# A change to a kernel

A Trainium2 kernel in raw Bass. Each change is traced through the code before it is run; then its result is given, and at the end why.

## The inputs

From the reference program:

~~~python
D_MODEL = 1024
BATCH = 1
SEQ = 128
DEPTH = 4
DEC_BATCH = 1
DEC_SEQ = 256
PAST_LEN = 128
GRID_W = 64
N_MIXERS = 3
N_LAYERS_DA = (DEPTH + 2) // 3
N_LAYERS_RWKV = (DEPTH + 1) // 3
N_LAYERS_SWA = DEPTH // 3
Q_BLOCK = 128
ROPE_BASE = 10000.0
NORM_EPS = 1e-6
D_FF = 4 * D_MODEL
NEG_INF = -1e30
DA_HEAD_DIM = 64
DA_HEADS = D_MODEL // (2 * DA_HEAD_DIM)
RWKV_HEAD = 64
RWKV_HEADS = D_MODEL // RWKV_HEAD
RWKV_DECAY_LORA = 64
RWKV_ICLR_LORA = 64
RWKV_GATE_LORA = 128
RWKV_GN_EPS = 64e-5
SWA_HEAD_DIM = 64
SWA_HEADS = D_MODEL // SWA_HEAD_DIM
SWA_KV_HEADS = SWA_HEADS // 4
SWA_GROUP = SWA_HEADS // SWA_KV_HEADS
WINDOW = 128
kernel_name = 'hybrid_diffusion_prefix_trunk_step'
f32 = jnp.float32
~~~

The reference program's inputs, by name, type and shape:

~~~text
x_prompt: float32 [1, 128, 1024]
x_sample: float32 [1, 256, 1024]
cache_da_k: float32 [1, 2, 128, 8, 128]
cache_da_v: float32 [1, 2, 128, 8, 128]
state_rwkv: float32 [1, 1, 2, 16, 64, 64]
cache_swa_k: float32 [1, 1, 128, 4, 64]
cache_swa_v: float32 [1, 1, 128, 4, 64]
c: float32 [1, 1024]
c_ctx: float32 [1024]
ada_w: float32 [4, 1024, 6144]
ada_b: float32 [4, 6144]
mlp_w1: float32 [4, 1024, 4096]
mlp_w2: float32 [4, 4096, 1024]
da_wqkv: float32 [2, 1024, 3072]
da_q_norm: float32 [2, 64]
da_k_norm: float32 [2, 64]
da_lambda: float32 [2, 4, 64]
da_subln: float32 [2, 128]
da_wo: float32 [2, 1024, 1024]
rwkv_mu: float32 [1, 6, 1024]
rwkv_wrkv: float32 [1, 3, 1024, 1024]
rwkv_w0: float32 [1, 2, 1024]
rwkv_w1: float32 [1, 2, 1024, 64]
rwkv_w2: float32 [1, 2, 64, 1024]
rwkv_a0: float32 [1, 2, 1024]
rwkv_a1: float32 [1, 2, 1024, 64]
rwkv_a2: float32 [1, 2, 64, 1024]
rwkv_g1: float32 [1, 1024, 128]
rwkv_g2: float32 [1, 128, 1024]
rwkv_k_k: float32 [1, 1024]
rwkv_k_a: float32 [1, 1024]
rwkv_r_k: float32 [1, 16, 64]
rwkv_ln_w: float32 [1, 1024]
rwkv_ln_b: float32 [1, 1024]
rwkv_wo: float32 [1, 1024, 1024]
swa_wqkv: float32 [1, 1024, 1536]
swa_q_norm: float32 [1, 64]
swa_k_norm: float32 [1, 64]
swa_sink: float32 [1, 16]
swa_wo: float32 [1, 1024, 1024]
~~~

## The kernel

This version passes the check below. Parts that the changes do not touch are left out, as marked.

~~~python
import math
from contextlib import ExitStack
import numpy as np
# ... lines 4 to 9 stand in the diff
P = 128
D = 1024
KT = D // P
CTX, LAT, PAST = 128, 256, 128
TOK = CTX + LAT
TT = TOK // P
DEPTH = 4
FF = 4 * D
FT = FF // P
HD = 64
GRID_W = 64
CH = 64
NCH = TOK // CH
LEVELS = 6
# ... lines 24 to 27 left out
SCALE = HD ** -0.5
GROUPS = ((0, slice(0, CTX)), (1, slice(CTX, TOK)))
SLAB = 256
SLOTS = 4
ADA_SLOTS = 3
ADA_UNITS = 6 * D // SLAB
CONST_COLS = {}
# ... lines 35 to 41 stand in the diff
def constants():
    c = np.zeros((P, CONST_N), np.float32)
# ... lines 44 to 66 left out
    first, levels, causal = np.zeros((P, 2, 64)), np.zeros((P, 2, LEVELS, 64)), np.zeros((P, 2, 2, 64))
    for z in range(2):
# ... lines 69 to 73 left out
        causal[:, z, 0] = row < col
        causal[:, z, 1] = row <= col
# ... lines 76 to 81 stand in the diff
    return c
def over(ap, n):
    return ap.unsqueeze(1).to_broadcast([ap.shape[0], n, ap.shape[1]])
def build(nc, I, O):
    ctx = ExitStack()
    with ctx:
        def sb(name, *shape):
            return ctx.enter_context(nc.sbuf_tensor(name, [P, *shape], F32))
        sems = {}
        def sem(name):
            if name not in sems:
                sems[name] = ctx.enter_context(nc.semaphore(name))
            return sems[name]
        const = sb("const", CONST_N)
        K = {n: const[:, s] for n, s in CONST_COLS.items()}
        band = K["band"].rearrange("p (b t) -> p b t", b=2)
        first = K["first"].rearrange("p (z t) -> p z t", z=2)
        levels = K["levels"].rearrange("p (z n t) -> p z n t", z=2, n=LEVELS)
        causal = K["causal"].rearrange("p (z t) -> p z t", z=2)
        xT = sb("xT", KT, TOK)
        hT = sb("hT", KT, TOK)
        slab = sb("slab", SLOTS, KT, SLAB)
        ada_slab = sb("ada_slab", ADA_SLOTS, KT, SLAB)
        mod = sb("mod", DEPTH, 48, 2)
        ada_b = sb("ada_b", DEPTH * 48)
        cond = sb("cond", KT, 2)
        rstd = sb("rstd", TOK)
# ... lines 109 to 123 stand in the diff
                self.at += n
                assert self.at <= self.of.shape[1], self.at
# ... lines 126 to 131 left out
        def base(name):
            return count.get(name, 0)
        def add(**kw):
            for k, v in kw.items():
                count[k] = count.get(k, 0) + v
        class Link:
            def __init__(self, eng, name, start=None):
                self.eng, self.name, self.sem, self.n = eng, name, sem(name), 0
                self.start = base(name) if start is None else start
            def __call__(self, ins):
                self.n += 1
                ins.then_inc(self.sem, 1)
                self.eng.wait_ge(self.sem, self.start + self.n)
            def close(self):
                add(**{self.name: self.n})
        def alone(eng):
            eng.wait_ge(sem("const_in"), 16)
        def start_at(eng, name, value):
            if not (isinstance(value, int) and value <= 0):
                eng.wait_ge(sem(name), value)
# ... lines 152 to 158 stand in the diff
            phases[name] = (len(run_after), len(runs), src)
            for r in runs:
                run_after.append((run_after[-1] if run_after else 0) + r)
        def cols(w, at):
            return w.rearrange("(k p) n -> p k n", p=P)[:, :, bass.ds(at, SLAB)]
        def load_unit(sp, name, u):
            start, _, src = phases[name]
            g = start + u
            if g >= SLOTS:
                sp.wait_ge(run_done, run_after[g - SLOTS])
            sp.dma_start(slab[:, g % SLOTS], src(u)).then_inc(slab_ready[g % SLOTS], 16)
# ... lines 170 to 173 left out
        def load_first(sp, following):
            if following:
                for u in range(min(SLOTS, phases[following][1])):
# ... lines 177 to 214 stand in the diff
                nc.scalar.activation(hT[:, k], xT[:, k], ACT.Square).then_inc(sem("sq_ready"), 1)
            act.wait_ge(sem("sum_done"), base("sum_done") + 1)
            nc.scalar.activation(rstd[:, :], bank(7, TOK), ACT.Sqrt, scale=1.0 / D, bias=K["eps"])\
                .then_inc(sem("std_ready"), 1)
            for k in range(KT):
                act.wait_ge(sem("xn_ready"), b + k + 1)
                for g, t in GROUPS:
                    ins = nc.scalar.activation(out(k, g), hT[:, k, t], ACT.Identity,
# ... lines 223 to 228 stand in the diff
                mm = nc.tensor.matmul(bank(7, TOK), K["ones"], hT[:, k], start=k == 0, stop=k == KT - 1)
            mm.then_inc(sem("sum_done"), 1)
        def norm_dve(dve, link):
            dve.wait_ge(sem("std_ready"), base("sum_done") + 1)
            link(nc.vector.reciprocal(rstd[:, :], rstd[:, :]))
            for k in range(KT):
                nc.vector.tensor_tensor(hT[:, k], xT[:, k], rstd[:, :], ALU.mult).then_inc(sem("xn_ready"), 1)
        def norm_counts():
            add(sq_ready=KT, sum_done=1)
        def in_place(k, g):
            return hT[:, k, GROUPS[g][1]]
        def has_h(pe, k):
            pe.wait_ge(sem("h_ready"), base("sq_ready") + k + 1)
        def flat(ap):
            return ap.rearrange("p a b -> p (a b)")
        def residual(layer, half, n, acc):
            for g, t in GROUPS:
                gate = flat(mod[:, layer, bass.ds(n + (3 * half + 2) * KT, 1), g:g + 1])
                x = flat(xT[:, bass.ds(n, 1), t])
                ins = nc.vector.scalar_tensor_tensor(x, acc[:, t], gate, x, ALU.mult, ALU.add)
# ... lines 249 to 260 stand in the diff
            ab = row(I["ada_b"].rearrange("l n -> (l n)"))
            loads = [(rows[0:96, 0], ab[0:96]), (rows[0:96, 1], ab[96:192])]
# ... lines 263 to 281 left out
            x_loads = [(xtok[:, 0], I["x_prompt"][0])] + [
                (xtok[:, 1 + t], I["x_sample"][0, t * P:(t + 1) * P]) for t in range(2)]
            with nc.Block() as block:
# ... lines 285 to 293 stand in the diff
                    for dst, s in loads:
                        act.dma_start(dst, s).then_inc(sem("rows_in"), 16)
                    for dst, s in x_loads:
                        act.dma_start(dst, s).then_inc(sem("x_in"), 16)
                    act.wait_ge(sem("rows_done"), 4)
                    nc.scalar.activation(sg[:, :], bank(3, 24)[:, 0:16], ACT.Sigmoid).then_inc(sem("sig_cond"), 1)
                    for j in range(2):
# ... lines 301 to 306 stand in the diff
                    pe.wait_ge(sem("rows_in"), 16 * len(loads))
                    for i, n in enumerate(n_rows):
                        nc.tensor.transpose(bank(i, n), rows[0:n, i], K["ident"][0:n, 0:n])\
                            .then_inc(sem("rows_done"), 1)
                    pe.wait_ge(sem("x_in"), 16 * TT)
                    for k in range(KT):
                        if k >= 2:
                            pe.wait_ge(sem("x_taken"), k - 1)
                        for t in range(TT):
# ... lines 316 to 327 stand in the diff
                    dve.wait_ge(sem("rows_done"), 4)
                    nc.vector.tensor_copy(ada_b[:, 0:96], bank(0, 96))
                    nc.vector.tensor_copy(ada_b[:, 96:192], bank(1, 96))
                    link(nc.vector.tensor_copy(vecs[:, :], bank(2, 120)))
                    dve.wait_ge(sem("sig_cond"), 1)
                    link(nc.vector.tensor_copy(small[:, :], bank(3, 24)[:, 16:24]))
                    nc.vector.tensor_tensor(cond[:, :, :].rearrange("p k g -> p g k"),
# ... lines 335 to 340 stand in the diff
                    for j in range(2):
                        s = small[:, 6 + j:7 + j]
                        link(nc.vector.tensor_scalar(s, s, 1.0 - lambda_init(3 * j), None, ALU.mult))
                    for j in range(2):
                        for m in range(2):
                            link(nc.vector.tensor_tensor(lam_in[:, j, 2 * m], lam_in[:, j, 2 * m],
                                                         lam_in[:, j, 2 * m + 1], ALU.mult))
                            nc.vector.tensor_reduce(lam[:, 4 * j + m:4 * j + m + 1], lam_in[:, j, 2 * m], AX_X,
                                                    ALU.add).then_inc(sem("lam_dots"), 1)
                        dve.wait_ge(sem("lam_exps"), j + 1)
# ... lines 351 to 467 stand in the diff
            start, n, _ = phases[name]
            for u in range(n):
                has_slab(pe, start + u)
                for j in range(2):
# ... lines 472 to 478 left out
                    mm.then_inc(run_done, 1)
        def wo_dve(dve, name, layer):
            runs = run_after[phases[name][0] - 1]
            for g in range(KT):
                dve.wait_ge(run_done, runs + g + 1)
                residual(layer, 0, g, bank(g % 2, TOK)).then_inc(acc_taken, 1)
# ... lines 485 to 525 left out
                                         bias=K["eps"]).then_inc(sem("head_std"), 1)
# ... lines 527 to 560 left out
        def turn_keys_pe(pe, kc, k, n, before):
# ... lines 562 to 564 left out
            pe.wait_ge(sem("head_std"), base("head_sq") + before)
# ... lines 566 to 570 left out
        def turn_keys_act(act, k, kout, n):
            b = base("keys_turned")
            for i in range(2):
                act.wait_ge(sem("keys_turned"), b + i + 1)
                for q in range(0, n, 4):
                    m = min(4, n - q)
                    src = bank((6, 2)[i] + q // 4, m, P)
                    dst = k[:, q:q + m, TOK:TOK + PAST] if i == 0 else \
                        kout[:, q * P:(q + m) * P].rearrange("p (c t) -> p c t", c=m)
                    ins = nc.scalar.activation(dst, src, ACT.Copy)
            ins.then_inc(sem("kout_ready"), 1)
        def da_phases(layer):
# ... lines 583 to 591 stand in the diff
            probs, pr, prT = c(2, 2, TOK), c(2, TOK), c(2, TOK)
            neg, total, inv = c(2, 4), c(2, 2), c(2, 2)
# ... lines 594 to 597 left out
            def dst(n):
# ... lines 599 to 602 left out
            with nc.Block() as block:
                @block.sync
                def _(sp):
                    load_phase(sp, name, f"wo{layer}")
                    sp.wait_ge(sem("kout_ready"), base("kout_ready") + 1)
                    sp.dma_start(O["new_da_k"][0, j].rearrange("t h d -> t (h d)"), kout).then_inc(sem("kv_stored"), 16)
                    sp.dma_start(O["new_da_v"][0, j].rearrange("t h d -> t (h d)"), v[:, 0])\
                        .then_inc(sem("kv_stored"), 16)
                @block.tensor
                def _(pe):
                    norm_pe(pe)
                    qk_pe(pe, start, n_tiles, dst, ws)
                    v_pe(pe, start, v_units, n_tiles)
                    turn_keys_pe(pe, kc, k, KT, n_tiles)
# ... lines 617 to 626 left out
                def _(dve):
                    link = Link(dve, "dve_step")
                    norm_dve(dve, link)
                    qk_dve(dve, link, n_tiles, dst, gain, ws)
                    link.close()
# ... lines 632 to 722 left out
            with nc.Block() as block:
                @block.sync
                def _(sp):
                    load_phase(sp, f"wo{layer}", following)
# ... lines 727 to 735 left out
                def _(act):
                    for h in range(KT):
                        nc.scalar.activation(hT[:, h], o[:, h], ACT.Square).then_inc(sem("o_sq"), 1)
                    for h in range(KT):
                        act.wait_ge(sem("o_sum"), sb_ + h + 1)
                        start_at(act, "o_norm", sb_ + h - 1)
                        nc.scalar.activation(ws["rinv"][:, h % 2], bank(2 + h % 2, TOK), ACT.Sqrt, scale=1.0 / P,
                                             bias=K["eps"]).then_inc(sem("o_std"), 1)
# ... lines 744 to 753 left out
            add(o_sq=KT, acc_taken=KT)
            stored["kv_stored"] = base("kv_stored")
# ... lines 756 to 763 stand in the diff
            kc, kout = c(KV), c(KV)
            probs, prT = c(2, 2, TOK), c(2, 2, TOK)
# ... lines 766 to 771 left out
            def dst(n):
# ... lines 773 to 776 left out
            with nc.Block() as block:
                @block.sync
                def _(sp):
                    load_phase(sp, name, f"wo{layer}")
                    sp.wait_ge(sem("kout_ready"), base("kout_ready") + 1)
# ... lines 782 to 925 left out
                def _(sp):
                    load_phase(sp, f"wo{layer}", following)
                @block.tensor
                def _(pe):
                    wo_pe(pe, f"wo{layer}", o, lambda k: None)
                @block.vector
                def _(dve):
                    wo_dve(dve, f"wo{layer}", layer)
# ... lines 934 to 940 left out
        def step_loads(sp, j, stage_in):
            if j == 0:
                sp.wait_ge(run_done, run_after[phases["wo1"][0] - 1])
# ... lines 944 to 947 left out
            for i, w in enumerate((I["rwkv_w2"][0].rearrange("z r d -> (z r) d"),
                                   I["rwkv_a2"][0].rearrange("z r d -> (z r) d"), I["rwkv_g2"][0])):
                sp.dma_start(slab[:, 3, i, 0:P], w[:, bass.ds(j * P, P)]).then_inc(sem("l_in"), 16)
# ... lines 951 to 954 left out
            for z in range(2):
                for hh in range(2):
                    r = slice(64 * hh, 64 * hh + 64)
                    sp.dma_start(stage_in[r, z, r], flat3(I["state_rwkv"][0, 0, z, bass.ds(j * 2 + hh, 1)]))\
# ... lines 959 to 966 stand in the diff
            shared = c.at
            PAD = TOK + 4
            hP, mixed, delta, w_mid = c(KT, PAD), c(2, 3, TOK), c(2, TOK), c(3, KT, P)
            PADS = (0, CTX + 2)
            with nc.Block() as block:
                @block.gpsimd
                def _(pool):
                    for at in (0, CTX + 1, CTX + 2, PAD - 1):
                        ins = nc.gpsimd.memset(hP[:, :, at:at + 1], 0.0)
                    ins.then_inc(sem("pads_zero"), 1)
                    nc.gpsimd.memset(stage_in, 0.0).then_inc(sem("stage_zero"), 1)
                    nc.gpsimd.memset(S, 0.0)
                @block.scalar
                def _(act):
# ... lines 981 to 988 left out
                    for i, f in enumerate((ACT.Tanh, ACT.Copy, ACT.Sigmoid)):
                        ins = nc.scalar.activation(mids[:, i], bank(2 + i, TOK), f)
# ... lines 991 to 997 left out
                        dve.wait_ge(sem("h_ready"), base("sq_ready") + k + 1)
# ... lines 999 to 1032 left out
                def _(sp):
                    step_loads(sp, 0, stage_in)
# ... lines 1035 to 1060 left out
                def __init__(self, eng, j):
                    self.eng, self.j, self.made = eng, j, {}
# ... lines 1063 to 1068 left out
                def link(self, name, ins):
                    self.inc(name, ins)
                    self.wait(name, self.made[name])
                def close(self):
                    for n, m in self.made.items():
                        assert m == PER[n], (n, m, PER[n])
# ... lines 1075 to 1085 left out
                def _(sp):
                    sp.wait_ge(sem("proj"), PER["proj"])
                    for j in range(1, KT):
                        step_loads(sp, j, stage_in)
                    sp.wait_ge(sem("proj"), KT * PER["proj"])
                    load_first(sp, f"wo{layer}")
# ... lines 1092 to 1375 left out
                        def link(ins):
                            st.link("dstep", ins)
# ... lines 1378 to 1462 left out
            with nc.Block() as block:
                @block.sync
                def _(sp):
                    load_phase(sp, f"wo{layer}", following)
                @block.tensor
                def _(pe):
                    wo_pe(pe, f"wo{layer}", hT, lambda k: None)
                @block.vector
# ... lines 1471 to 1478 stand in the diff
                def _(pe):
                    for t in range(TT):
# ... lines 1481 to 1489 left out
                def _(dve):
                    for n in range(2 * TT):
                        dve.wait_ge(sem("y_turned"), n + 1)
                        nc.vector.tensor_copy(ytok[:, n // 2, (n % 2) * 512:(n % 2 + 1) * 512], bank(n % 2, 512))\
                            .then_inc(sem("y_taken"), 1)
                @block.sync
                def _(sp):
                    for t in range(TT):
                        sp.wait_ge(sem("y_taken"), 2 * (t + 1))
                        dst = O["y_prompt"][0] if t == 0 else O["y_sample"][0, (t - 1) * P:t * P]
                        sp.dma_start(dst, ytok[:, t]).then_inc(sem("out"), 16)
                    sp.wait_ge(sem("out"), 16 * TT)
                    for n, v in stored.items():
                        sp.wait_ge(sem(n), v)
        stored = {}
# ... lines 1505 to 1516 stand in the diff
          "swa_q_norm swa_k_norm swa_sink swa_wo").split()
OUTPUTS = {"y_prompt": (1, CTX, D), "y_sample": (1, LAT, D), "new_da_k": (1, 2, CTX, 8, P), "new_da_v": (1, 2, CTX, 8, P),
           "new_state_rwkv": (1, 1, 2, 16, HD, HD), "new_swa_k": (1, 1, CTX, 4, HD), "new_swa_v": (1, 1, CTX, 4, HD)}
def kernel(**inputs):
# ... lines 1521 to 1525 left out
    I = {n[3:]: nc.dram_tensor(n, a.shape, mybir.dt.from_np(a.dtype), kind="ExternalInput").ap()
         for n, a in arrays.items()}
    O = {n: nc.dram_tensor(f"out_{n}", s, F32, kind="ExternalOutput").ap() for n, s in OUTPUTS.items()}
# ... lines 1529 to 1531 left out
~~~

## The check

Each version is built for the chip and then run in the instruction-level simulator with its race detector on. The run must end, and the outputs must be finite and agree with the reference within bounds. A version can fail by a data race, a semaphore race, a deadlock, NaN or inf, wrong values, a read of memory that it has not written, or a refusal by the build. The simulator fills memory that was never written with NaN and refuses most reads of bytes that still belong to an earlier tile. The race detector takes semaphore waits and drains, with what follows from them, as order. Queue order serves between TensorE's matmuls and transposes, except in the row-tile case below; on another engine it does not order a compute instruction's write after an earlier compute instruction's read, whatever the distance. It also counts as data races, when nothing orders them, two engines on one PSUM bank and 32-partition quadrant, reads included; two matmuls from different row tiles of one tiling mode into one bank and quadrant; and two Pool instructions in which different Q7 cores both read or both write the same 16 partitions, the cores being counted from each operand's start partition. A wait on an engine's compute instruction covers its earlier compute instructions. Most reads of SBUF or PSUM bytes last written under another tensor's name are refused, padding included.

## Change 1, to the kernel above

~~~diff
--- before.py
+++ after.py
@@ -4,6 +4,7 @@
 import concourse.bass as bass
 from concourse import mybir
 F32 = mybir.dt.float32
+F32R = mybir.dt.float32r
 ACT = mybir.ActivationFunctionType
 ALU = mybir.AluOpType
 AX_X = mybir.AxisListType.X
@@ -35,7 +36,7 @@
 _at = 0
 for _name, _n in (("ident", P), ("blocks", P), ("ones", P), ("swap32", P), ("swap64", P), ("cos", LAT), ("sin", LAT),
                   ("band", 2 * TOK), ("eye64", 64), ("first", 2 * 64), ("levels", 2 * LEVELS * 64),
-                  ("causal", 2 * 128), ("restart", TOK), ("eps", 1), ("gn_eps", 1)):
+                  ("causal", 2 * 128), ("add_parts", 12), ("restart", TOK), ("eps", 1), ("gn_eps", 1)):
     CONST_COLS[_name] = slice(_at, _at + _n)
     _at += _n
 CONST_N = _at
@@ -76,6 +77,7 @@
     c[:, CONST_COLS["first"]] = first.reshape(P, -1)
     c[:, CONST_COLS["levels"]] = levels.reshape(P, -1)
     c[:, CONST_COLS["causal"]] = causal.reshape(P, -1)
+    c[:, CONST_COLS["add_parts"]] = (p < 24) & (p // 4 == q[:, :12] // 2) & (p % 2 == q[:, :12] % 2)
     c[:, CONST_COLS["restart"]] = (np.arange(TOK) % CH != 0)[None, :]
     c[:, CONST_COLS["eps"]] = EPS
     c[:, CONST_COLS["gn_eps"]] = GN_EPS
@@ -109,15 +111,15 @@
         small = sb("small", 8)
         vecs = sb("vecs", 120)
         lam = sb("lam", 8)
-        arena = sb("arena", 27900)
+        ROOM = 27900
         psum = ctx.enter_context(nc.psum_tensor("psum", [P, 8, 512], F32))
         def bank(b, *shape):
             n = int(np.prod(shape))
             v = psum[:, b, 0:n]
             return v if len(shape) == 1 else v.rearrange("p (a b) -> p a b", a=shape[0])
         class Carve:
-            def __init__(self, of=None):
-                self.at, self.of = 0, arena[:, :] if of is None else of
+            def __init__(self, of):
+                self.at, self.of = 0, of
             def __call__(self, *shape):
                 n = int(np.prod(shape))
                 v = self.of[:, self.at:self.at + n]
@@ -152,7 +154,7 @@
                 if not isinstance(value, int):
                     alone(eng)
         slab_ready = [sem(f"slab_ready{s}") for s in range(SLOTS)]
-        run_done, acc_taken = sem("run_done"), sem("acc_taken")
+        run_done, acc_taken, split_ready = sem("run_done"), sem("acc_taken"), sem("split_ready")
         run_after = []
         phases = {}
         def phase(name, runs, src):
@@ -177,38 +179,49 @@
                     load_unit(sp, following, u)
         def has_slab(pe, u, it=0):
             pe.wait_ge(slab_ready[u % SLOTS], 16 * (u // SLOTS + 1) + it * 16)
-        ADA_STEPS = ADA_UNITS // ADA_SLOTS
-        def ada_load(sp, layer, it):
-            for s in range(ADA_SLOTS):
-                a = layer * ADA_STEPS + it
-                start_at(sp, "ada_used", (a - 1) * ADA_SLOTS + (s + 1))
-                sp.dma_start(ada_slab[:, s], cols(I["ada_w"][layer], (it * ADA_SLOTS + s) * SLAB))\
-                    .then_inc(sem(f"ada_ready{s}"), 16)
-        def ada_products(pe, layer, it, s):
-            a = layer * ADA_STEPS + it
-            pe.wait_ge(sem(f"ada_ready{s}"), (a + 1) * 16)
-            if s == 0:
-                start_at(pe, "mod_step", a)
-            for j in range(2):
-                at = 2 * (2 * s + j)
-                for k in range(KT):
-                    mm = nc.tensor.matmul(psum[:, 6, at:at + 2], ada_slab[:, s, k, j * P:(j + 1) * P], cond[:, k, :],
-                                          start=k == 0, stop=k == KT - 1)
-            mm.then_inc(sem("ada_used"), 1)
+        ADA_GROUP = 6
+        ADA_GROUPS = ADA_UNITS // ADA_GROUP
+        PAD4 = 4 * (ADA_GROUP - 1)
+        CONDW = 2 * PAD4 + 4
+        def window(cw, k, s):
+            return cw[:, k, PAD4 - 4 * s:PAD4 - 4 * s + 4 * ADA_GROUP]
+        def ada_load(sp, layer, it, s):
+            start_at(sp, "ada_free", layer * ADA_UNITS + s + 1 - ADA_SLOTS + it * ADA_GROUP)
+            sp.dma_start(ada_slab[:, s % ADA_SLOTS], cols(I["ada_w"][layer], (it * ADA_GROUP + s) * SLAB))\
+                .then_inc(sem(f"ada_ready{s % ADA_SLOTS}"), 16)
+        def ada_ready(eng, layer, it, s):
+            loads = (layer * ADA_UNITS + s) // ADA_SLOTS + 1
+            eng.wait_ge(sem(f"ada_ready{s % ADA_SLOTS}"), loads * 16 + it * (16 * ADA_GROUP // ADA_SLOTS))
+        def ada_rows(act, layer, it, done, first, rows):
+            act.wait_ge(sem(done), first + it * ADA_GROUP)
+            nc.scalar.activation(rows[0:4 * ADA_GROUP, :], psum[0:4 * ADA_GROUP, 6, 0:SLAB], ACT.Copy)\
+                .then_inc(sem("rows_ready"), 1)
+        def mod_cols(h):
+            return psum[:, 7, 2 * ADA_GROUP * h:2 * ADA_GROUP * (h + 1)]
+        def ada_turn(pe, layer, it, rows):
+            g = layer * ADA_GROUPS + it
+            pe.wait_ge(sem("rows_ready"), g + 1)
+            start_at(pe, "mod_step", g)
+            for h in range(2):
+                mm = nc.tensor.matmul(mod_cols(h), rows[0:4 * ADA_GROUP, h * P:(h + 1) * P],
+                                      K["add_parts"][0:4 * ADA_GROUP], start=True, stop=True)
+            mm.then_inc(sem("rows_turned"), 1)
         def ada_take(dve, layer, it):
-            a = layer * ADA_STEPS + it
-            dve.wait_ge(sem("ada_used"), (a + 1) * ADA_SLOTS)
-            n = 2 * ADA_SLOTS
-            nc.vector.tensor_tensor(
-                mod[:, layer, bass.ds(it * n, n), :], bank(6, n, 2),
-                ada_b[:, bass.ds(it * n + layer * 48, n)].unsqueeze(2).to_broadcast([P, n, 2]),
-                ALU.add).then_inc(sem("mod_step"), 1)
+            g = layer * ADA_GROUPS + it
+            dve.wait_ge(sem("rows_turned"), g + 1)
+            n = 2 * ADA_GROUP
+            dst = mod[:, layer, bass.ds(it * n, n), :].rearrange("p (s h) g -> p h s g", h=2)
+            b = ada_b[:, bass.ds(it * n + layer * 48, n)].rearrange("p (s h) -> p h s", h=2)
+            for h in range(2):
+                ins = nc.vector.tensor_tensor(dst[:, h], mod_cols(h).rearrange("p (s g) -> p s g", g=2),
+                                              b[:, h].unsqueeze(2).to_broadcast([P, ADA_GROUP, 2]), ALU.add)
+            ins.then_inc(sem("mod_step"), 1)
         def ada_scale(dve, layer):
-            dve.wait_ge(sem("mod_step"), (layer + 1) * ADA_STEPS)
+            dve.wait_ge(sem("mod_step"), (layer + 1) * ADA_GROUPS)
             for c in (1, 4):
                 m = mod[:, layer, c * KT:(c + 1) * KT, :]
                 nc.vector.tensor_scalar(m, m, 1.0, None, ALU.add).then_inc(sem("mod_ready"), 1)
-        def norm_act(act, layer, half, out):
+        def norm_act(act, layer, half, out, upper=None):
             b = base("sq_ready")
             act.wait_ge(sem("mod_ready"), 2 * (layer + 1))
             for k in range(KT):
@@ -223,6 +236,12 @@
                                                scale=mod[:, layer, (3 * half + 1) * KT + k, g:g + 1],
                                                bias=mod[:, layer, 3 * half * KT + k, g:g + 1])
                 ins.then_inc(sem("h_ready"), 1)
+                if upper is not None and k >= 1:
+                    act.wait_ge(sem("h_ready"), b + k)
+                    nc.scalar.activation(upper[:, 0, k - 1], hT[:, k - 1], ACT.Copy).then_inc(sem("h_hi"), 1)
+            if upper is not None:
+                act.wait_ge(sem("h_ready"), b + KT)
+                nc.scalar.activation(upper[:, 0, KT - 1], hT[:, KT - 1], ACT.Copy).then_inc(sem("h_hi"), 1)
         def norm_pe(pe):
             for k in range(KT):
                 pe.wait_ge(sem("sq_ready"), base("sq_ready") + k + 1)
@@ -249,12 +268,13 @@
             return ins
         def lambda_init(i):
             return 0.8 - 0.6 * math.exp(-0.3 * i)
-        def setup(following):
-            carve = Carve()
+        def setup(following, room):
+            carve = Carve(room)
             xtok = carve(TT, D)
             rows = carve(4, P)
             lam_in = carve(2, 4, HD)
             sg = carve(16)
+            cond_pad, mod_rows = carve(KT, CONDW), carve(SLAB)
             n_rows = (96, 96, 120, 24)
             def row(v):
                 return v.rearrange("(r p) -> r p", p=P)
@@ -285,9 +305,11 @@
                 @block.sync
                 def _(sp):
                     sp.dma_start(const[:, :], I["consts"]).then_inc(sem("const_in"), 16)
-                    ada_load(sp, 0, 0)
-                    with sp.Fori(1, ADA_STEPS) as it:
-                        ada_load(sp, 0, it)
+                    for s in range(ADA_GROUP):
+                        ada_load(sp, 0, 0, s)
+                    with sp.Fori(1, ADA_GROUPS) as it:
+                        for s in range(ADA_GROUP):
+                            ada_load(sp, 0, it, s)
                     load_first(sp, following)
                 @block.scalar
                 def _(act):
@@ -301,6 +323,12 @@
                         act.wait_ge(sem("lam_dots"), 2 * (j + 1))
                         nc.scalar.activation(lam[:, 4 * j:4 * j + 2], lam[:, 4 * j:4 * j + 2], ACT.Exp)\
                             .then_inc(sem("lam_exps"), 1)
+                    with act.Fori(0, ADA_GROUPS) as it:
+                        ada_rows(act, 0, it, "ada_free", ADA_GROUP, mod_rows)
+                @block.gpsimd
+                def _(pool):
+                    nc.gpsimd.memset(mod_rows, 0.0).then_inc(sem("ada_mult"), 1)
+                    nc.gpsimd.memset(cond_pad, 0.0).then_inc(sem("pad_zero"), 1)
                 @block.tensor
                 def _(pe):
                     pe.wait_ge(sem("const_in"), 16)
@@ -316,12 +344,19 @@
                             mm = nc.tensor.transpose(bank(4 + k % 2, TT, P)[:, t], xtok[:, t, k * P:(k + 1) * P],
                                                      K["ident"])
                         mm.then_inc(sem("x_turned"), 1)
-                    pe.wait_ge(sem("cond_ready"), 1)
-                    for s in range(ADA_SLOTS):
-                        ada_products(pe, 0, 0, s)
-                    with pe.Fori(1, ADA_STEPS) as it:
-                        for s in range(ADA_SLOTS):
-                            ada_products(pe, 0, it, s)
+                    pe.wait_ge(sem("cond_ready"), 2)
+                    def group(it):
+                        for s in range(ADA_GROUP):
+                            ada_ready(pe, 0, it, s)
+                            for k in range(KT):
+                                mm = nc.tensor.matmul(psum[0:4 * ADA_GROUP, 6, 0:SLAB], window(cond_pad, k, s),
+                                                      ada_slab[:, s % ADA_SLOTS, k], start=s == 0 and k == 0,
+                                                      stop=s == ADA_GROUP - 1 and k == KT - 1)
+                            mm.then_inc(sem("ada_free"), 1)
+                        ada_turn(pe, 0, it, mod_rows)
+                    group(0)
+                    with pe.Fori(1, ADA_GROUPS) as it:
+                        group(it)
                 @block.vector
                 def _(dve):
                     link = Link(dve, "dve_step")
@@ -335,6 +370,9 @@
                                             bank(3, 24)[:, 0:16].rearrange("p (g k) -> p g k", g=2),
                                             sg.rearrange("p (g k) -> p g k", g=2), ALU.mult)\
                         .then_inc(sem("cond_ready"), 1)
+                    dve.wait_ge(sem("cond_ready"), 1)
+                    dve.wait_ge(sem("pad_zero"), 1)
+                    nc.vector.tensor_copy(cond_pad[:, :, PAD4:PAD4 + 2], cond[:, :, :]).then_inc(sem("cond_ready"), 1)
                     for k in range(KT):
                         dve.wait_ge(sem("x_turned"), k + 1)
                         nc.vector.tensor_copy(xT[:, k], bank(4 + k % 2, TOK)).then_inc(sem("x_taken"), 1)
@@ -351,117 +389,189 @@
                         link(nc.vector.tensor_scalar(lam[:, 4 * j + 2:4 * j + 3], lam[:, 4 * j:4 * j + 1],
                                                      lam[:, 4 * j + 1:4 * j + 2], lambda_init(3 * j),
                                                      ALU.subtract, ALU.add))
-                    ada_take(dve, 0, 0)
-                    with dve.Fori(1, ADA_STEPS) as it:
+                    with dve.Fori(0, ADA_GROUPS) as it:
                         ada_take(dve, 0, it)
                     ada_scale(dve, 0)
                     link.close()
-        UP_STEPS, DOWN_STEPS = FF // SLAB // SLOTS, D // SLAB
+        QUARTERS, UNITS = 4, 2 * SLOTS
         def mlp_phases(layer):
-            w2 = I["mlp_w2"][layer].rearrange("(g k p) n -> g p k n", g=SLOTS, p=P)
-            phase(f"up{layer}", [2] * (FF // SLAB), lambda u: cols(I["mlp_w1"][layer], u * SLAB))
-            phase(f"down{layer}", [2] * (SLOTS * DOWN_STEPS),
-                  lambda u: w2[u % SLOTS, :, :, (u // SLOTS) * SLAB:(u // SLOTS + 1) * SLAB])
+            def src(u):
+                q, r = divmod(u, UNITS)
+                return mlp_slab(layer, q, r)
+            phase(f"mlp{layer}", [2] * (QUARTERS * UNITS), src)
+        def mlp_slab(layer, q, r):
+            if r < SLOTS:
+                return cols(I["mlp_w1"][layer], (q * SLOTS + r) * SLAB)
+            w2 = I["mlp_w2"][layer].rearrange("(k p) n -> p k n", p=P)
+            return w2[:, bass.ds(q * KT, KT), (r - SLOTS) * SLAB:(r - SLOTS + 1) * SLAB]
         def mlp(layer, following):
-            carve = Carve()
-            hid = carve(FT, TOK)
             more = layer + 1 < DEPTH
-            up, down = phases[f"up{layer}"][0], phases[f"down{layer}"][0]
-            w2 = I["mlp_w2"][layer].rearrange("(g k p) n -> g p k n", g=SLOTS, p=P)
-            runs = run_after[up - 1]
-            runs_down = run_after[down - 1]
-            taken, hid_base = base("acc_taken"), base("hid_ready")
-            def tile(n):
-                return flat(hid[:, bass.ds(n, 1), :])
-            with nc.Block() as block:
-                @block.sync
-                def _(sp):
-                    if more:
-                        ada_load(sp, layer + 1, 0)
-                    with sp.Fori(1, UP_STEPS) as i:
-                        for s in range(SLOTS):
-                            sp.wait_ge(run_done, runs + (i - 1) * 2 * SLOTS + 2 * (s + 1))
-                            alone(sp)
-                            sp.dma_start(slab[:, (up + s) % SLOTS], cols(I["mlp_w1"][layer], (i * SLOTS + s) * SLAB))\
-                                .then_inc(slab_ready[(up + s) % SLOTS], 16)
+            L = layer + 1
+            start = phases[f"mlp{layer}"][0]
+            runs = run_after[start - 1]
+            taken, up_taken, sb, hb = base("acc_taken"), base("up_taken"), base("split_ready"), base("hid_ready")
+            LAST = QUARTERS - 1
+            ada_base = (L - 1) * ADA_UNITS
+            with nc.sbuf_tensor(f"parts{layer}", [P, 4 * KT * TOK + 6 * KT * SLAB + KT * CONDW], F32R) as parts, \
+                    nc.sbuf_tensor(f"room_mlp{layer}", [P, SLAB + 4 * TOK], F32) as room:
+                c = Carve(parts[:, :])
+                h, hid = c(2, KT, TOK), c(2, KT, TOK)
+                r = Carve(room[:, :])
+                mod_rows, square = r(SLAB), r(4, TOK)
+                w, aw, cw = c(2, 2, KT, SLAB), c(2, KT, SLAB), c(KT, CONDW)
+                with nc.Block() as block:
+                    @block.sync
+                    def _(sp):
+                        def quarter(i, last):
+                            for r in range(UNITS):
+                                if not (last and r >= SLOTS):
+                                    sp.wait_ge(split_ready, sb + r + 1 + i * UNITS)
+                                    if not last:
+                                        alone(sp)
+                                    q, n = divmod(r + SLOTS, UNITS)
+                                    slot = (start + r) % SLOTS
+                                    sp.dma_start(slab[:, slot], mlp_slab(layer, i + q, n)).then_inc(slab_ready[slot], 16)
+                                if more and r < ADA_GROUP:
+                                    ada_load(sp, L, i, r)
+                        with sp.Fori(0, LAST) as i:
+                            quarter(i, False)
+                        quarter(LAST, True)
+                        load_first(sp, following)
+                    @block.tensor
+                    def _(pe):
+                        def product(out, x, y, first, last):
+                            for n, (a, b) in enumerate(((0, 0), (0, 1), (1, 0))):
+                                mm = nc.tensor.matmul(out, x(a), y(b), start=first and n == 0, stop=last and n == 2)
+                            return mm
+                        def quarter(i):
+                            for r in range(UNITS):
+                                pe.wait_ge(split_ready, sb + r + 1 + i * UNITS)
+                                for j in range(2):
+                                    n = (2 * r + j) % KT
+                                    if (n >= 2) == (r < SLOTS):
+                                        pe.wait_ge(sem("up_taken"), up_taken + (n - 1 if r < SLOTS else n + 7) + i * KT)
+                                    else:
+                                        pe.wait_ge(acc_taken, taken + n - 1 + i * KT)
+                                    for k in range(KT):
+                                        if r == SLOTS and j == 0:
+                                            pe.wait_ge(sem("hid_ready"), hb + k + 1 + i * KT)
+                                        mm = product(bank(j, TOK), lambda a: w[:, r % 2, a, k, j * P:(j + 1) * P],
+                                                     lambda b: (h if r < SLOTS else hid)[:, b, k], k == 0, k == KT - 1)
+                                    mm.then_inc(run_done, 1)
+                                if more and 1 <= r <= ADA_GROUP:
+                                    s = r - 1
+                                    pe.wait_ge(sem("ada_free"), L * ADA_UNITS + s + 1 + i * ADA_GROUP)
+                                    for a in range(2):
+                                        for k in range(KT):
+                                            mm = nc.tensor.matmul(psum[0:4 * ADA_GROUP, 6, 0:SLAB], window(cw, k, s), aw[:, a, k],
+                                                                  start=s == 0 and a == 0 and k == 0,
+                                                                  stop=s == ADA_GROUP - 1 and a == 1 and k == KT - 1)
+                                    mm.then_inc(sem("ada_mult"), 1)
+                            if more:
+                                ada_turn(pe, L, i, mod_rows)
+                        norm_pe(pe)
+                        for k in range(KT):
+                            pe.wait_ge(sem("h_split"), base("h_split") + k + 1)
                         if more:
-                            ada_load(sp, layer + 1, i)
-                    for s in range(SLOTS):
-                        load_unit(sp, f"down{layer}", s)
-                    if more:
-                        ada_load(sp, layer + 1, UP_STEPS)
-                    with sp.Fori(1, DOWN_STEPS) as i:
-                        for s in range(SLOTS):
-                            sp.wait_ge(run_done, runs_down + (i - 1) * 2 * SLOTS + 2 * (s + 1))
-                            alone(sp)
-                            sp.dma_start(slab[:, (down + s) % SLOTS], w2[s][:, :, bass.ds(i * SLAB, SLAB)])\
-                                .then_inc(slab_ready[(down + s) % SLOTS], 16)
+                            pe.wait_ge(sem("cond_split"), layer + 1)
+                        with pe.Fori(0, QUARTERS) as i:
+                            quarter(i)
+                    @block.scalar
+                    def _(act):
+                        def hi(r, i):
+                            g = start + r
+                            act.wait_ge(slab_ready[g % SLOTS], 16 * (g // SLOTS + 1) + i * (16 * UNITS // SLOTS))
+                            act.wait_ge(run_done, runs + 2 * max(r - 1, 0) + i * 2 * UNITS)
+                            nc.scalar.activation(w[:, r % 2, 0], slab[:, g % SLOTS], ACT.Copy).then_inc(sem("hi_ready"), 1)
+                        def hid_hi(n, i):
+                            act.wait_ge(run_done, runs + n + 1 + i * 2 * UNITS)
+                            nc.scalar.activation(hT[:, n], bank(n % 2, TOK), ACT.Relu).then_inc(sem("up_taken"), 1)
+                            act.wait_ge(sem("up_taken"), up_taken + n + 1 + i * KT)
+                            nc.scalar.activation(hid[:, 0, n], hT[:, n], ACT.Square).then_inc(sem("hid_hi"), 1)
+                        def quarter(i, last):
+                            for r in range(UNITS):
+                                if 1 <= r <= SLOTS:
+                                    hid_hi(2 * r - 1, i)
+                                if not (last and r == UNITS - 1):
+                                    hi(r + 1, i)
+                                if more and 1 <= r <= ADA_GROUP:
+                                    s = r - 1
+                                    ada_ready(act, L, i, s)
+                                    act.wait_ge(sem("ada_mult"), ada_base + 1 + s + i * ADA_GROUP)
+                                    nc.scalar.activation(aw[:, 0], ada_slab[:, s % ADA_SLOTS], ACT.Copy)\
+                                        .then_inc(sem("ada_hi"), 1)
+                                if r < SLOTS:
+                                    hid_hi(2 * r, i)
+                            if more:
+                                ada_rows(act, L, i, "ada_mult", 1 + ada_base + ADA_GROUP, mod_rows)
+                        hi(0, 0)
+                        norm_act(act, layer, 1, in_place, upper=h)
+                        with act.Fori(0, LAST) as i:
+                            quarter(i, False)
+                        quarter(LAST, True)
+                    @block.gpsimd
+                    def _(pool):
                         if more:
-                            ada_load(sp, layer + 1, i + UP_STEPS)
-                    load_first(sp, following)
-                @block.tensor
-                def _(pe):
-                    norm_pe(pe)
-                    for k in range(KT):
-                        has_h(pe, k)
-                    with pe.Fori(0, UP_STEPS) as i:
-                        for s in range(SLOTS):
-                            has_slab(pe, up + s, i)
-                            for j in range(2):
-                                pe.wait_ge(acc_taken, taken - 1 + i * 2 * SLOTS + (2 * s + j))
-                                for k in range(KT):
-                                    mm = nc.tensor.matmul(bank(j, TOK), slab[:, (up + s) % SLOTS, k, j * P:(j + 1) * P],
-                                                          hT[:, k], start=k == 0, stop=k == KT - 1)
-                                mm.then_inc(run_done, 1)
-                            if more and s < ADA_SLOTS:
-                                ada_products(pe, layer + 1, i, s)
-                    with pe.Fori(0, DOWN_STEPS) as i:
-                        for s in range(SLOTS):
-                            has_slab(pe, down + s, i)
-                            pe.wait_ge(sem("hid_ready"), hid_base + KT * (s + 1))
-                            for j in range(2):
-                                if s == 0:
-                                    pe.wait_ge(acc_taken, taken + FT - 1 + i * 2 + j)
-                                for k in range(KT):
-                                    mm = nc.tensor.matmul(bank(j, TOK), slab[:, (down + s) % SLOTS, k, j * P:(j + 1) * P],
-                                                          hid[:, s * KT + k], start=s == 0 and k == 0,
-                                                          stop=s == SLOTS - 1 and k == KT - 1)
-                                mm.then_inc(run_done, 1)
-                            if more and s < ADA_SLOTS:
-                                ada_products(pe, layer + 1, i + UP_STEPS, s)
-                @block.scalar
-                def _(act):
-                    norm_act(act, layer, 1, in_place)
-                    with act.Fori(0, UP_STEPS) as i:
-                        for n in range(2 * SLOTS):
-                            act.wait_ge(run_done, runs + i * 2 * SLOTS + (n + 1))
-                            nc.scalar.activation(tile(i * 2 * SLOTS + n), bank(n % 2, TOK), ACT.Relu)\
-                                .then_inc(acc_taken, 1)
-                @block.gpsimd
-                def _(pool):
-                    with pool.Fori(0, UP_STEPS) as i:
-                        for n in range(2 * SLOTS):
-                            h = tile(i * 2 * SLOTS + n)
-                            pool.wait_ge(acc_taken, taken + i * 2 * SLOTS + (n + 1))
-                            nc.gpsimd.tensor_tensor(h, h, h, ALU.mult).then_inc(sem("hid_ready"), 1)
-                @block.vector
-                def _(dve):
-                    link = Link(dve, "dve_step")
-                    norm_dve(dve, link)
-                    link.close()
-                    if more:
-                        with dve.Fori(0, UP_STEPS) as i:
-                            ada_take(dve, layer + 1, i)
-                    with dve.Fori(0, DOWN_STEPS) as i:
-                        for j in range(2):
-                            dve.wait_ge(run_done, runs_down + i * 2 * SLOTS + 2 * SLOTS - 1 + j)
-                            residual(layer, 1, i * 2 + j, bank(j, TOK)).then_inc(acc_taken, 1)
+                            nc.gpsimd.memset(cw.bitcast(F32), 0.0).then_inc(sem("cw_zero"), 1)
+                        for k in range(KT):
+                            pool.wait_ge(sem("h_hi"), base("h_split") + k + 1)
+                            nc.gpsimd.tensor_tensor(h[:, 1, k], hT[:, k], h[:, 0, k].bitcast(F32), ALU.subtract)\
+                                .then_inc(sem("h_split"), 1)
+                        with pool.Fori(0, QUARTERS) as i:
+                            for n in range(KT):
+                                pool.wait_ge(sem("hid_hi"), hb + n + 1 + i * KT)
+                                pool.wait_ge(sem("hid_sq"), hb + n + 1 + i * KT)
+                                nc.gpsimd.tensor_tensor(hid[:, 1, n], square[:, n % 4], hid[:, 0, n].bitcast(F32), ALU.subtract)\
+                                    .then_inc(sem("hid_ready"), 1)
+                    @block.vector
+                    def _(dve):
+                        def lo(r, i):
+                            dve.wait_ge(sem("hi_ready"), sb + r + 1 + i * UNITS)
+                            nc.vector.tensor_tensor(w[:, r % 2, 1], slab[:, (start + r) % SLOTS], w[:, r % 2, 0].bitcast(F32),
+                                                    ALU.subtract).then_inc(split_ready, 1)
+                        def take(r, j, i):
+                            if r < SLOTS:
+                                n = 2 * r + j
+                                dve.wait_ge(sem("up_taken"), up_taken + n + 1 + i * KT)
+                                if n >= 4:
+                                    dve.wait_ge(sem("hid_ready"), hb + n - 3 + i * KT)
+                                nc.vector.tensor_tensor(square[:, n % 4], hT[:, n], hT[:, n], ALU.mult)\
+                                    .then_inc(sem("hid_sq"), 1)
+                            else:
+                                dve.wait_ge(run_done, runs + 2 * r + j + 1 + i * 2 * UNITS)
+                                residual(layer, 1, 2 * (r - SLOTS) + j, bank(j, TOK)).then_inc(acc_taken, 1)
+                        def quarter(i, last):
+                            for r in range(UNITS):
+                                if r >= 1:
+                                    take(r - 1, 1, i)
+                                if not (last and r == UNITS - 1):
+                                    lo(r + 1, i)
+                                if more and 1 <= r <= ADA_GROUP:
+                                    s = r - 1
+                                    dve.wait_ge(sem("ada_hi"), ada_base + s + 1 + i * ADA_GROUP)
+                                    nc.vector.tensor_tensor(aw[:, 1], ada_slab[:, s % ADA_SLOTS], aw[:, 0].bitcast(F32),
+                                                            ALU.subtract).then_inc(sem("ada_free"), 1)
+                                take(r, 0, i)
+                            take(UNITS - 1, 1, i)
+                            if more:
+                                ada_take(dve, L, i)
+                        lo(0, 0)
+                        link = Link(dve, "dve_step")
                         if more:
-                            ada_take(dve, layer + 1, i + UP_STEPS)
-                    if more:
-                        ada_scale(dve, layer + 1)
+                            dve.wait_ge(sem("cw_zero"), layer + 1)
+                            own = cw[:, :, CONDW // 2 - 2:CONDW // 2]
+                            link(nc.vector.tensor_copy(own, cond[:, :, :]))
+                            nc.vector.tensor_tensor(cw[:, :, CONDW // 2:CONDW // 2 + 2], cond[:, :, :], own.bitcast(F32),
+                                                    ALU.subtract).then_inc(sem("cond_split"), 1)
+                        norm_dve(dve, link)
+                        with dve.Fori(0, LAST) as i:
+                            quarter(i, False)
+                        quarter(LAST, True)
+                        if more:
+                            ada_scale(dve, L)
+                        link.close()
             norm_counts()
-            add(acc_taken=FT + KT, hid_ready=FT)
+            add(acc_taken=FT, up_taken=FT, hid_ready=FT, split_ready=UNITS * QUARTERS, h_split=KT)
         def wo_phase(name, w):
             phase(name, [2] * (D // SLAB), lambda u: cols(w, u * SLAB))
         def wo_pe(pe, name, src, ready):
@@ -583,9 +693,9 @@
             j = layer // 3
             phase(f"qkv{layer}", [2] * 8 + [3] * 4, lambda u: cols(I["da_wqkv"][j], u * SLAB))
             wo_phase(f"wo{layer}", I["da_wo"][j])
-        def da(layer, following):
+        def da(layer, following, room):
             j = layer // 3
-            c = Carve()
+            c = Carve(room)
             q, k, v, o = c(KT, TOK), c(KT, TOK + PAST), c(TT + 1, D), c(KT, TOK)
             ws = {"raw": c(2, TOK), "sq": c(2, TOK), "rinv": c(2, TOK), "turn": c(2, LAT)}
             kc, kout = c(D), c(D)
@@ -756,8 +866,8 @@
         def swa_phases(layer):
             phase(f"qkv{layer}", [2] * 5 + [3], lambda u: cols(I["swa_wqkv"][0], u * SLAB))
             wo_phase(f"wo{layer}", I["swa_wo"][0])
-        def swa(layer, following):
-            c = Carve()
+        def swa(layer, following, room):
+            c = Carve(room)
             KV = SLAB
             q, k, k2, v, o = c(KT, TOK), c(2, TOK + PAST), c(2, TOK + PAST), c(TT + 1, KV), c(KT, TOK)
             ws = {"raw": c(2, TOK), "sq": c(2, TOK), "rinv": c(2, TOK), "turn": c(2, LAT)}
@@ -959,8 +1069,8 @@
                         .then_inc(sem("state_in"), 16)
         def rwkv_phases(layer):
             wo_phase(f"wo{layer}", I["rwkv_wo"][0])
-        def rwkv(layer, following):
-            c = Carve()
+        def rwkv(layer, following, room):
+            c = Carve(room)
             xs = c(3, KT, TOK)
             mids = c(3, TOK)
             stage_in, stage_out, S = c(2, P), c(2, P), c(2, 2, P)
@@ -1471,8 +1581,8 @@
                 def _(dve):
                     wo_dve(dve, f"wo{layer}", layer)
             add(acc_taken=KT)
-        def finish():
-            carve = Carve()
+        def finish(room):
+            carve = Carve(room)
             ytok = carve(TT, D)
             with nc.Block() as block:
                 @block.tensor
@@ -1505,12 +1615,17 @@
         for layer in range(DEPTH):
             (da_phases, rwkv_phases, swa_phases)[layer % 3](layer)
             mlp_phases(layer)
-        setup("qkv0")
+        def room(name):
+            return nc.sbuf_tensor(f"room_{name}", [P, ROOM], F32)
+        with room("setup") as r:
+            setup("qkv0", r[:, :])
         for layer in range(DEPTH):
-            (da, rwkv, swa)[layer % 3](layer, f"up{layer}")
+            with room(layer) as r:
+                (da, rwkv, swa)[layer % 3](layer, f"mlp{layer}", r[:, :])
             follow = {0: None, 1: "qkv2", 2: "qkv3", 3: None}[layer]
             mlp(layer, follow)
-        finish()
+        with room("finish") as r:
+            finish(r[:, :])
 INPUTS = ("x_prompt x_sample cache_da_k cache_da_v state_rwkv cache_swa_k cache_swa_v c c_ctx ada_w ada_b mlp_w1 mlp_w2 "
           "da_wqkv da_q_norm da_k_norm da_lambda da_subln da_wo rwkv_mu rwkv_wrkv rwkv_w0 rwkv_w1 rwkv_w2 rwkv_a0 "
           "rwkv_a1 rwkv_a2 rwkv_g1 rwkv_g2 rwkv_k_k rwkv_k_a rwkv_r_k rwkv_ln_w rwkv_ln_b rwkv_wo swa_wqkv "
~~~

### Trace

1. Hunks in order.
- `F32R` alias.
- Constant column `add_parts`, 12 wide, and its fill.
- `arena` replaced by `ROOM`; `Carve` needs a source.
- Semaphore `split_ready`.
- Ada helpers: groups of 6 units, bank 6 partitions 0:24, bank 7 columns 0:24; `ada_free`, `ada_ready*`, `rows_ready`, `rows_turned`, `mod_step`.
- `norm_act(upper)`: copies `hT` into `h[:, 0]`; `h_hi`.
- `setup`: `cond_pad`, `mod_rows`, loops of 4 groups, Pool memsets (`ada_mult`, `pad_zero`), `cond_ready` up to 2.
- `mlp`: one phase of 32 units; tensors `parts` (F32R) and `room_mlp`; banks 0, 1, 6, 7; `hi_ready`, `up_taken`, `hid_hi`, `hid_sq`, `ada_hi`, `cw_zero`, `cond_split`, `h_split`.
- `da`, `swa`, `rwkv`, `finish` and the driver each get a `room_*` tensor.

2. Space. `parts` is 12288+12288+352 = 24928 words and `room_mlp` 1792, together 26720, below the 27900 of the old arena. The carve of `parts` adds to 24928 exactly. `const` grows by 48 bytes.

3. Ada indexing. PAD4 = 20, CONDW = 44. `window` for s=0 is 20:44, for s=5 is 0:24. Columns 20:22 (hi) and 22:24 (lo) land on output rows 4s..4s+3. `add_parts` maps row p to column 2(p//4)+p%2 = 2s+g, which sums hi and lo. Unit 6·it+s, half h, is chunk 12·it+2s+h, which is what `"p (s h) g -> p h s g"` addresses. In setup columns 22:24 are zero. The definitions of `p` and `q` are left out.

4. PSUM flags. Both `ada_turn` matmuls use `start=True` in bank 7. Does the second erase the first? The Trainium skill, PSUM — Partial Sum Buffer, states that `first_mm` clears bits and leaves data; nothing accumulates afterwards. The bank 6 group stays open while banks 0 and 1 start groups, and the zero region is one bank. Both K=24 matmuls start at partition 0, one row tile.

5. Setup order. Pool's memset of `mod_rows` against ACT's copy: `pad_zero` rides on the later Pool instruction; DVE waits for it, raises `cond_ready` to 2, PE waits for 2, ACT waits `ada_free` 6. Ordered. The next bank 6 group follows `pe.wait_ge(sem("rows_ready"), g + 1)`. Bank 7 is rewritten after `mod_step` ≥ g. ACT rewrites `mod_rows` at `ada_free` 12, 18, 24, raised by matmuls later than the previous turn. `ada_load` thresholds: −2, −1, 0 are skipped, s=3 waits 1, and it=3, s=5 waits 21, the release of unit 20 in slot 2.

6. Ada in `mlp`, L=1. Entry values: `ada_free` 24, `ada_mult` 1, `ada_hi` 0. For s=0, i=0: load waits 22, `ada_ready0` 9·16 (eight loads in setup, then this one), ACT waits `ada_mult` 1, DVE `ada_hi` 1, PE `ada_free` 25. For s=5, i=3: ACT waits 24, PE 48, `ada_rows` 25. For L=2, `ada_base` 24 gives 25, the exit value. `aw` is rewritten only after the previous `ada_mult`; the slab slot is released by DVE, which followed ACT's read. `cw` is zeroed, filled after `cw_zero`, read after `cond_split`. Bank 7's Sqrt read is an earlier ACT instruction than the one raising `rows_ready`.

7. Weights. Unit r+4 is loaded into slot (start+r)%4 after `split_ready` sb+r+1+8i, which follows both reads of that slot. `hi` waits 16(g//4+1)+32i, two loads per slot and quarter. `w[:, r % 2]` was last read by unit r−2: hi(2,0) waits runs+2, hi(8,i) runs+14+16i, hi(1,i) runs+16i; each is the completion of that unit. The phase keeps 32 units and 64 runs, as up and down did, so later phase numbers are unchanged.

8. Banks 0 and 1. Up tile n≥2 waits `up_taken`+n−1, the Relu of tile n−2. Up tile 0 waits taken+8i−1 (down tile 6 of the previous quarter), tile 1 waits taken+8i. Down tiles 0 and 1 wait `up_taken`+7 and +8; down n≥2 wait `acc_taken`+n−1. DVE adds 32 = FT, as `add` records. No two engines share a bank unordered.

9. Reuse of `hT`, `hid`, `square`, `xT`. The first Relu into `hT[:, n]` follows `run_done`, and PE waited for all `h_split`, which covers Pool's reads and, through `h_hi`, ACT's copies. In later quarters the Square and the DVE multiply of `hT[:, n]` lead to `hid_ready`, which PE takes at r=4. `square` slot n%4: n=4 waits hb+1, n=7 hb+4; n<4 is covered through `up_taken`, `run_done` and `hid_ready`. Does `residual` read `xT[:, n]` of the previous quarter on queue order alone? PE's wait for taken+8i at up tile 1 precedes the `run_done` that DVE waits for, which closes it.

10. Progress, one quarter. `hi(0,0)` and `lo(0,0)` need only the slab preloaded by the `wo` block. r=0: hi(1), lo(1), tiles 0 and 1. r=1: ACT does hid_hi(1), hi(2) at runs+2, ada s=0 (loaded by SP at r=0); DVE raises `ada_free` before take(1,0). r=4: DVE does take(3,1) first, so Pool reaches `hid_ready` 8 for PE. s=5 is loaded at SP r=5 after lo(5) and needed at r=6. r=7: hi(8) needs SP's r=4 load; `ada_rows`, `ada_turn` and `ada_take` follow in a chain. The last quarter skips hi(8) and lo(8), leaving 32 splits. No cycle appears.

11. New names. Every printed read in `parts`, `room_mlp` and `room_setup` has a writer above. Output stores still in flight from a freed room: `v[:, 0]` of `da` lies at word 7168, inside the 12288 words that the old `hid` overwrote, and shares `kv_stored` with `kout`. Most mixer bodies are left out.

12. Legality and values. Pool touches SBUF only, all operands from partition 0. No DMA has an F32R destination. Both matmul operands are F32R in `mlp` and F32 in setup and `ada_turn`. The Trainium skill, TensorE page, notes nothing against this; on F32R engine outputs, or an F32 memset under an F32R matmul operand, the Trainium skill does not say. The three-term product drops only lo·lo, and four partial residual adds equal the full sum.

13. Weighing. No printed line gives a race, a cycle, an unwritten read or an index error. The remaining risks are a refusal around F32R, first, and a stale-name read in an omitted mixer body, second; neither follows from printed code. The riskiest new access is the rewrite of `w[:, r % 2, 0]` under PE's reads, closed by `act.wait_ge(run_done, runs + 2 * max(r - 1, 0) + i * 2 * UNITS)`. The forecast is a pass.

Verdict before the run: it passes the check (chance of passing: 62 in 100).

### Result

The version passed the check.

## Why change 1 passed

A near version failed with a data race:

~~~text
PsumBankConflict: PSUM bank conflict (core 0): DVE READ(psum) and the earlier PE WRITE(psum) both use PSUM bank 6, partitions 0-31, and nothing orders them: the earlier instruction is PE instruction #86 and engine DVE is only synchronized with PE instructions through #78.
Prior Instruction I-300 :  PE Matmult out=[dt.float32@psum_set+3072:[[4096, 24], [1, 256]]] in=[dt.float32@ada_slab_set+1792:[[6144, 128], [1, 256]], dt.float32@room_setup_set+4440:[[27900, 128], [1, 24]]] start_tensor_calc=False stop_tensor_calc=False tile_size=(128, 32) tile_position=(0, 0)  update:S[ada_free]++1
[cut]
~~~

From that version to this one:

~~~diff
--- before.py
+++ after.py
@@ -197,7 +197,6 @@
             nc.scalar.activation(rows[0:4 * ADA_GROUP, :], psum[0:4 * ADA_GROUP, 6, 0:SLAB], ACT.Copy)\
                 .then_inc(sem("rows_ready"), 1)
-        def bank6_cols(h):
-            at = SLAB + 2 * ADA_GROUP * h
-            return psum[:, 6, at:at + 2 * ADA_GROUP]
+        def mod_cols(h):
+            return psum[:, 7, 2 * ADA_GROUP * h:2 * ADA_GROUP * (h + 1)]
         def ada_turn(pe, layer, it, rows):
             g = layer * ADA_GROUPS + it
@@ -205,5 +204,5 @@
             start_at(pe, "mod_step", g)
             for h in range(2):
-                mm = nc.tensor.matmul(bank6_cols(h), rows[0:4 * ADA_GROUP, h * P:(h + 1) * P],
+                mm = nc.tensor.matmul(mod_cols(h), rows[0:4 * ADA_GROUP, h * P:(h + 1) * P],
                                       K["add_parts"][0:4 * ADA_GROUP], start=True, stop=True)
             mm.then_inc(sem("rows_turned"), 1)
@@ -215,5 +214,5 @@
             b = ada_b[:, bass.ds(it * n + layer * 48, n)].rearrange("p (s h) -> p h s", h=2)
             for h in range(2):
-                ins = nc.vector.tensor_tensor(dst[:, h], bank6_cols(h).rearrange("p (s g) -> p s g", g=2),
+                ins = nc.vector.tensor_tensor(dst[:, h], mod_cols(h).rearrange("p (s g) -> p s g", g=2),
                                               b[:, h].unsqueeze(2).to_broadcast([P, ADA_GROUP, 2]), ALU.add)
             ins.then_inc(sem("mod_step"), 1)
~~~

The tightest place is the PSUM bank that holds the turned modulation columns. In `setup`, after `ada_turn`, PE goes straight to the next group and writes `psum[0:4 * ADA_GROUP, 6, 0:SLAB]` behind `ada_ready` alone. Its wait for DVE, `start_at(pe, "mod_step", g)`, stands only in front of the next turn.

In the near version `bank6_cols` placed the turned columns in bank 6, from column `SLAB` on. The message shows I-300, a 24×256 matmul on `ada_slab` and `room_setup` raising `ada_free`, unordered with a DVE read of bank 6, partitions 0-31. The message is cut there, but in `setup` only `ada_take` reads bank 6 on DVE. DVE waits on `rows_turned`, which does not cover matmuls PE issues later.

The rule comes from the message and agrees with the Trainium skill, PSUM — Partial Sum Buffer: two engines on one bank and quadrant collide even on disjoint columns. The old code also read bank 6 on DVE, but `if s == 0: start_at(pe, "mod_step", a)` held the next products back.

`return psum[:, 7, 2 * ADA_GROUP * h:2 * ADA_GROUP * (h + 1)]` separates the two. PE rewrites bank 7 in a turn only after `mod_step` reaches g, and bank 6 only after `rows_ready` shows ACT's copy complete.

The trace in hindsight. The forecast was right, decided by step 5: "Bank 7 is rewritten after `mod_step` ≥ g", with bank 6 behind `rows_ready`. No step noted that PE's next bank 6 group overlaps `ada_take` in `setup`, which makes bank 7 the deciding line; step 13 named the `w` rewrite instead.

Steps 3 and 11 rested on left-out lines (`p`, `q`, the mixer bodies). Step 12 had no stated rule for F32R outputs. The result settles that the build accepts the F32R operands, that no stale-name read occurs and that values stay within bounds in the simulator. F32R rounding on a chip: not run.

To carry over. When a change adds a second PE result that another engine drains, list what PE writes next before it waits for that drain. Those writes must go to another bank or quadrant, or be held back behind the wait, since disjoint columns of one bank still collide.
